# A change to a kernel

A Trainium2 kernel in Tile. Each change is traced through the code before it is run; then its result is given, and at the end why.

## The inputs

From the reference program:

~~~python
D_MODEL = 1024
BATCH = 1
SEQ = 1024
DEPTH = 2
HEAD_DIM = 64
DIFF_HEADS = D_MODEL // (4 * HEAD_DIM)
FOX_HEADS = D_MODEL // (2 * HEAD_DIM)
DIFF_QK = DIFF_HEADS * 2 * HEAD_DIM
DIFF_V = DIFF_HEADS * 2 * HEAD_DIM
FOX_QK = FOX_HEADS * HEAD_DIM
FOX_V = FOX_HEADS * HEAD_DIM
ATTN_IN_SPLIT = (DIFF_QK, DIFF_QK, DIFF_V, FOX_QK, FOX_QK, FOX_V, FOX_HEADS)
ATTN_IN_WIDTH = sum(ATTN_IN_SPLIT)
ATTN_OUT_WIDTH = DIFF_V + FOX_V
Q_BLOCK = 128
FORGET_BIAS_INIT = 3.0
RNN_BLOCK_W = 128
RNN_WIDTH = (4 * D_MODEL // 3) // RNN_BLOCK_W * RNN_BLOCK_W
RNN_BLOCKS = RNN_WIDTH // RNN_BLOCK_W
CONV_WIDTH = 4
RG_C = 8.0
D_FF = 4 * D_MODEL
PLE_DIM = 256
N_ATTN_LAYERS = (DEPTH + 1) // 2
N_REC_LAYERS = DEPTH // 2
NORM_EPS = 1e-6
SUBLN_EPS = 1e-5
kernel_name = "hybrid_diff_fox_rglru_block"
~~~

The reference program's inputs, by name, type and shape:

~~~text
x: float32 [1, 1024, 1024]
p: float32 [2, 1, 1024, 256]
ln_mix_pre: float32 [2, 1024]
ln_mix_post: float32 [2, 1024]
ln_mlp_pre: float32 [2, 1024]
ln_mlp_post: float32 [2, 1024]
mlp_w_up: float32 [2, 1024, 4096]
mlp_w_down: float32 [2, 4096, 1024]
ple_w_proj: float32 [2, 256, 1024]
ple_norm: float32 [2, 1024]
ple_w_gate: float32 [2, 1024, 1024]
attn_w_in: float32 [1, 1024, 3080]
attn_b_forget: float32 [1, 8]
attn_w_out: float32 [1, 1024, 1024]
diff_lambda_q1: float32 [1, 64]
diff_lambda_k1: float32 [1, 64]
diff_lambda_q2: float32 [1, 64]
diff_lambda_k2: float32 [1, 64]
diff_subln: float32 [1, 128]
rec_w_in: float32 [1, 1024, 2560]
rec_conv_w: float32 [1, 4, 1280]
rec_conv_b: float32 [1, 1280]
rec_wx: float32 [1, 10, 128, 128]
rec_bx: float32 [1, 1280]
rec_wa: float32 [1, 10, 128, 128]
rec_ba: float32 [1, 1280]
rec_a_param: float32 [1, 1280]
rec_w_out: float32 [1, 1280, 1024]
~~~

## The kernel

This version passes the check below.

~~~python
import math
from contextlib import ExitStack
import concourse.bass as bass
import concourse.tile as tile
from concourse import bass_utils, mybir
from concourse.masks import make_identity
from concourse._compat import with_exitstack
F32 = mybir.dt.float32
F32R = mybir.dt.float32r
BF16 = mybir.dt.bfloat16
AF = mybir.ActivationFunctionType
ALU = mybir.AluOpType
PSUM = bass.MemoryType.PSUM
DRAM = bass.MemoryType.DRAM
P = 128
S = 1024
D = 1024
NT = S // P
KB = D // P
HD = 64
DH = 4
FH = 8
PD = 256
FF = 4096
RW = 1280
RB = RW // P
EPS = 1e-6
SUB_EPS = 1e-5
LAM_INIT = 0.8 - 0.6 * math.exp(-0.3 * 0)
NEG = -1.0e30
BIG = 3.0e38
WE = 1056
LEAD = 6
NPRE = 4
NLEAD = 8
@with_exitstack
def tile_hybrid_trunk(
    ctx: ExitStack,
    tc: tile.TileContext,
    x, p, ln_mix_pre, ln_mix_post, ln_mlp_pre, ln_mlp_post, mlp_w_up, mlp_w_down,
    ple_w_proj, ple_norm, ple_w_gate, attn_w_in, attn_b_forget, attn_w_out,
    diff_lambda_q1, diff_lambda_k1, diff_lambda_q2, diff_lambda_k2, diff_subln,
    rec_w_in, rec_conv_w, rec_conv_b, rec_wx, rec_bx, rec_wa, rec_ba,
    rec_a_param, rec_w_out,
    out,
    stop_after=None,
):
    nc = tc.nc
    def f32(ap):
        return ap.bitcast(F32)
    const = ctx.enter_context(tc.tile_pool(name="const", bufs=1))
    dram = ctx.enter_context(tc.tile_pool(name="dram", bufs=1, space=DRAM))
    upool = ctx.enter_context(tc.tile_pool(name="upool", bufs=1))
    wpool = ctx.enter_context(tc.tile_pool(name="wpool", bufs=3))
    rpool = ctx.enter_context(tc.tile_pool(name="rpool", bufs=4))
    ps = ctx.enter_context(tc.tile_pool(name="ps", bufs=2, space=PSUM))
    ident = const.tile([P, P], F32, name="ident")
    make_identity(nc, ident)
    nhalf = const.tile([P, 1], F32, name="nhalf")
    nc.vector.memset(nhalf, -0.5)
    one1 = const.tile([P, 1], F32, name="one1")
    nc.vector.memset(one1, 1.0)
    def row_tile():
        return rpool.tile([P, D], F32, name="row")
    u_h = [upool.tile([P, KB, 512], F32R, name=f"uh{t}") for t in range(2)]
    u_l = [upool.tile([P, KB, 512], F32R, name=f"ul{t}") for t in range(2)]
    hD = [dram.tile([P, D], F32, name=f"hD{t}") for t in range(NT)]
    eD = [[dram.tile([P, D], F32, name=f"eD{l}_{t}") for t in range(NT)] for l in range(2)]
    def bank(tag):
        return ps.tile([P, 512], F32, name=tag, bufs=2 if tag == "tp" else 1)
    turn_ = [0]
    def any_bank():
        turn_[0] += 1
        return bank(("mm", "tp", "av", "tp")[turn_[0] % 4])
    def split(dst_h, dst_l, src):
        nc.scalar.copy(out=dst_h, in_=src)
        nc.vector.tensor_tensor(out=dst_l, in0=src, in1=f32(dst_h), op=ALU.subtract)
    class W:
        pass
    wslots = [(wpool, "wA", 3)] * 3
    wcount = [0]
    def stage(src, a, n):
        raw = wpool.tile([P, WE], F32, name="wraw", bufs=2)
        pool, tag, nb = wslots[wcount[0] % len(wslots)]
        wcount[0] += 1
        wh = pool.tile([P, WE], F32R, name=tag + "h", bufs=nb)
        wl = pool.tile([P, WE], F32R, name=tag + "l", bufs=nb)
        tot = a * n
        nc.sync.dma_start(out=raw[:, :tot].rearrange("p (a n) -> p a n", n=n), in_=src)
        split(wh[:, :tot], wl[:, :tot], raw[:, :tot])
        w = W()
        w.h = wh[:, :tot].rearrange("p (a n) -> p a n", n=n)
        w.l = wl[:, :tot].rearrange("p (a n) -> p a n", n=n)
        return w
    def stage_k(wap, k0, nk, c0, ncol):
        src = wap[k0 * P:(k0 + nk) * P, c0:c0 + ncol].rearrange("(k q) c -> q k c", q=P)
        return stage(src, nk, ncol)
    def stage_row(wap, r0):
        return stage_k(wap, r0, 1, 0, D)
    def mm3(dst, lh, ll, rh, rl, start, stop):
        nc.tensor.matmul(dst, lh, rh, start=start, stop=False)
        nc.tensor.matmul(dst, lh, rl, start=False, stop=False)
        nc.tensor.matmul(dst, ll, rh, start=False, stop=stop)
    def feat_group(dst, w, th):
        for kb in range(KB):
            mm3(dst, w.h[:, kb, :], w.l[:, kb, :], u_h[th][:, kb, :], u_l[th][:, kb, :],
                kb == 0, kb == KB - 1)
    def tok_group(dst, tb, pick, kbs=range(KB), lhs=None, start=True, stop=True):
        th, j = divmod(tb, 4)
        sl = slice(j * P, (j + 1) * P)
        for kb in kbs:
            if lhs is None:
                lh, ll = u_h[th][:, kb, sl], u_l[th][:, kb, sl]
            else:
                lh, ll = lhs(kb, th, sl)
            rh, rl = pick(kb)
            mm3(dst, lh, ll, rh, rl, start and kb == kbs[0], stop and kb == kbs[-1])
    def rms(small, junk, src, n=D, eps=EPS, scale=1.0):
        ss = small.tile([P, 1], F32, name="ss", bufs=4)
        nc.scalar.activation(out=junk, in_=src, func=AF.Square, scale=scale, accum_out=ss)
        ms = small.tile([P, 1], F32, name="ms", bufs=4)
        nc.gpsimd.tensor_scalar(out=ms, in0=ss, scalar1=1.0 / n, scalar2=eps,
                                op0=ALU.mult, op1=ALU.add)
        rs = small.tile([P, 1], F32, name="rs", bufs=4)
        nc.gpsimd.tensor_tensor(out=rs, in0=ms, in1=nhalf, op=ALU.pow)
        return rs
    def scale_gain(dst, src, rs, g):
        nc.vector.scalar_tensor_tensor(out=dst, in0=src, scalar=rs, in1=g,
                                       op0=ALU.mult, op1=ALU.mult)
    def to_u(tb, n):
        th, j = divmod(tb, 4)
        for hf in range(2):
            tp = any_bank()
            for q in range(4):
                kb = hf * 4 + q
                nc.tensor.transpose(tp[:, q * P:(q + 1) * P], n[:, kb * P:(kb + 1) * P], ident)
            dh = u_h[th][:, hf * 4:(hf + 1) * 4, j * P:(j + 1) * P]
            dl = u_l[th][:, hf * 4:(hf + 1) * 4, j * P:(j + 1) * P]
            split(dh, dl, tp.rearrange("p (k t) -> p k t", t=P))
    pend = []
    def to_u_later(tb, n):
        pend.append((tb, n))
    def need_u(tbs):
        todo = [q for q in pend if q[0] in tbs]
        pend[:] = [q for q in pend if q[0] not in tbs]
        for tb, n in todo:
            to_u(tb, n)
    def drain(keep):
        need_u([q[0] for q in pend[:max(0, len(pend) - keep)]])
    def bcast_row(dst, row):
        nc.sync.dma_start(out=dst, in_=row.broadcast_to(list(dst.shape)))
    def log_sigmoid(dst, z, work):
        shp = list(z.shape)
        def t(n):
            return work.tile(shp, F32, name=f"ls_{n}")
        az, e, d, t1, t2, acc = t("az"), t("e"), t("d"), t("t1"), t("t2"), t("acc")
        nc.vector.scalar_tensor_tensor(out=az, in0=z, scalar=-1.0, in1=z, op0=ALU.mult, op1=ALU.max)
        nc.scalar.activation(out=e, in_=az, func=AF.Exp, scale=-1.0)
        nc.vector.tensor_scalar(out=d, in0=e, scalar1=2.0, scalar2=None, op0=ALU.add)
        nc.vector.reciprocal(out=d, in_=d)
        nc.vector.tensor_tensor(out=t1, in0=e, in1=d, op=ALU.mult)
        nc.vector.tensor_tensor(out=t2, in0=t1, in1=t1, op=ALU.mult)
        nc.vector.memset(acc, 1.0 / 17.0)
        for k in range(15, 0, -2):
            nc.vector.tensor_tensor(out=acc, in0=acc, in1=t2, op=ALU.mult)
            nc.vector.tensor_scalar(out=acc, in0=acc, scalar1=1.0 / k, scalar2=None, op0=ALU.add)
        nc.vector.tensor_tensor(out=acc, in0=acc, in1=t1, op=ALU.mult)
        nc.vector.tensor_scalar(out=d, in0=z, scalar1=0.0, scalar2=None, op0=ALU.min)
        nc.vector.scalar_tensor_tensor(out=dst, in0=acc, scalar=-2.0, in1=d, op0=ALU.mult, op1=ALU.add)
    cols = const.tile([P, 81], F32, name="cols")
    lsp = const.tile([P, RB], F32, name="lsp")
    nlsp = const.tile([P, RB], F32, name="nlsp")
    bfg = const.tile([P, FH], F32, name="bfg")
    neglam = const.tile([P, 1], F32, name="neglam")
    CW, CB, BX, BA, AP_, SUB = 0, 40, 50, 60, 70, 80
    rows = const.tile([81, P], F32, name="rows")
    def load_small():
        nc.sync.dma_start(out=rows[0:40, :], in_=rec_conv_w[0].rearrange("j (n q) -> (j n) q", q=P))
        for off, ap in ((CB, rec_conv_b), (BX, rec_bx), (BA, rec_ba), (AP_, rec_a_param)):
            nc.sync.dma_start(out=rows[off:off + RB, :], in_=ap[0].rearrange("(n q) -> n q", q=P))
        nc.sync.dma_start(out=rows[80:81, :], in_=diff_subln)
    def setup_small(work):
        tp = bank("tp")
        nc.tensor.transpose(tp[:, 0:81], rows, ident[0:81, 0:81])
        nc.scalar.copy(out=cols, in_=tp[:, 0:81])
        log_sigmoid(lsp, cols[:, AP_:AP_ + RB], work)
        nc.vector.tensor_scalar(out=lsp, in0=lsp, scalar1=8.0, scalar2=None, op0=ALU.mult)
        nc.vector.tensor_scalar(out=nlsp, in0=lsp, scalar1=-1.0, scalar2=None, op0=ALU.mult)
        nc.vector.tensor_scalar(out=cols[:, SUB:SUB + 1], in0=cols[:, SUB:SUB + 1],
                                scalar1=1.0 - LAM_INIT, scalar2=None, op0=ALU.mult)
        tmp = work.tile([P, 512], F32, name="st", bufs=2)
        lv = tmp[:, 0:4 * HD].rearrange("p (a d) -> p a d", d=HD)
        for i, ap in enumerate((diff_lambda_q1, diff_lambda_k1, diff_lambda_q2, diff_lambda_k2)):
            bcast_row(lv[:, i, :], ap)
        pr = tmp[:, 256:256 + HD]
        ls = tmp[:, 384:386]
        for i in range(2):
            nc.vector.tensor_tensor_reduce(out=pr, in0=lv[:, 2 * i, :], in1=lv[:, 2 * i + 1, :],
                                           scale=1.0, scalar=0.0, op0=ALU.mult, op1=ALU.add,
                                           accum_out=ls[:, i:i + 1])
        nc.scalar.activation(out=ls, in_=ls, func=AF.Exp)
        nc.vector.tensor_tensor(out=neglam, in0=ls[:, 1:2], in1=ls[:, 0:1], op=ALU.subtract)
        nc.vector.tensor_scalar(out=neglam, in0=neglam, scalar1=-LAM_INIT, scalar2=None, op0=ALU.add)
    def ple_setup(layer, work, pt_tag=("pt", 2), ph_tag="pth_", pl_tag="ptl_", hl_bufs=2, own=None):
        wt, g_ = [], []
        def weights():
            if own is None:
                g_.append(wpool.tile([P, WE], F32, name="wraw", bufs=2)[:, 0:D])
            else:
                g_.append(work.tile([P, D], F32, name="gx", bufs=3))
            bcast_row(g_[0], ple_norm[layer:layer + 1, :])
            for r in range(2):
                if own is None:
                    w = stage_row(ple_w_proj[layer], r)
                    wt.append((w.h[:, 0, :], w.l[:, 0, :]))
                else:
                    wh, wl = own()
                    rw = wpool.tile([P, WE], F32, name="wraw", bufs=2)
                    nc.sync.dma_start(out=rw[:, 0:D], in_=ple_w_proj[layer, r * P:(r + 1) * P, :])
                    split(wh, wl, rw[:, 0:D])
                    wt.append((wh, wl))
        ready = {}
        def prep(tb):
            if not wt:
                weights()
            pt = work.tile([P, PD], F32, name=pt_tag[0], bufs=pt_tag[1])
            nc.sync.dma_start(out=pt, in_=p[layer, 0, tb * P:(tb + 1) * P, :])
            tp = bank("tp")
            for q in range(2):
                nc.tensor.transpose(tp[:, q * P:(q + 1) * P], pt[:, q * P:(q + 1) * P], ident)
            ph = work.tile([P, PD], F32R, name=ph_tag, bufs=hl_bufs)
            pl = work.tile([P, PD], F32R, name=pl_tag, bufs=hl_bufs)
            split(ph, pl, tp[:, 0:PD])
            ready[tb] = (ph, pl)
        def one(tb):
            if tb not in ready:
                prep(tb)
            ph, pl = ready.pop(tb)
            acc = ps.tile([P, D], F32, name="sc")
            for nh in range(2):
                cs = slice(nh * 512, (nh + 1) * 512)
                for k in range(2):
                    ks = slice(k * P, (k + 1) * P)
                    mm3(acc[:, cs], ph[:, ks], pl[:, ks], wt[k][0][:, cs], wt[k][1][:, cs],
                        k == 0, k == 1)
            e = row_tile()
            rs = rms(work, e, acc)
            scale_gain(e, acc, rs, g_[0])
            nc.sync.dma_start(out=eD[layer][tb], in_=e)
        return prep, one
    def mixer_attention(woD):
        qD = [dram.tile([P, S], F32, name=f"qD{b}") for b in range(8)]
        kD = [dram.tile([P, S], F32, name=f"kD{b}") for b in range(8)]
        vD = [dram.tile([S, 256], F32, name=f"vD{b}") for b in range(4)]
        oD = [dram.tile([P, S], F32, name=f"oD{b}") for b in range(8)]
        offs = [P * (q * (q + 1)) // 2 for q in range(NT + 1)]
        frD = dram.tile([FH, offs[NT]], F32, name="frD")
        w_in = attn_w_in[0]
        with ExitStack() as cx:
            at = cx.enter_context(tc.tile_pool(name="at", bufs=1))
            zt = at.tile([P, NT, FH], F32, name="zt")
            upfront = [True]
            def feat_tile(c0, dst, scale):
                ws = []
                def group(th):
                    if not ws:
                        ws.append(stage_k(w_in, 0, KB, c0, P))
                    acc = any_bank() if upfront[0] else bank("mm")
                    need_u(range(th * 4, th * 4 + 4))
                    feat_group(acc, ws[0], th)
                    st = at.tile([P, 512], F32, name="st", bufs=2)
                    nc.scalar.mul(out=st, in_=acc, mul=scale)
                    nc.sync.dma_start(out=dst[:, th * 512:(th + 1) * 512], in_=st)
                return [lambda th=th: group(th) for th in range(2)]
            def tok_chunk(c0, dst, extra=0, ws=None):
                n = 256 + extra
                ws = [] if ws is None else ws
                def group(tb):
                    if not ws:
                        ws.extend(stage_k(w_in, 4 * i, 4, c0, n) for i in range(2))
                    acc = any_bank() if upfront[0] else bank("mm")
                    need_u([tb])
                    tok_group(acc[:, 0:n], tb,
                              lambda kb: (ws[kb // 4].h[:, kb % 4, :], ws[kb // 4].l[:, kb % 4, :]))
                    st = at.tile([P, 512], F32, name="st", bufs=2)
                    nc.scalar.copy(out=st[:, 0:256], in_=acc[:, 0:256])
                    nc.sync.dma_start(out=dst[tb * P:(tb + 1) * P, :], in_=st[:, 0:256])
                    if extra:
                        nc.vector.tensor_tensor(out=zt[:, tb, :], in0=acc[:, 256:n], in1=bfg, op=ALU.add)
                return [lambda tb=tb: group(tb) for tb in range(NT)]
            def load_dup(src, m):
                d = row_tile()
                for hf in range(2):
                    nc.sync.dma_start(out=d[hf * HD:(hf + 1) * HD, :], in_=src[m * HD:(m + 1) * HD, :])
                return d
            def load_map(blk, m):
                kd = load_dup(kD[blk], m)
                kh = at.tile([P, S], F32R, name="kh", bufs=3)
                kl = at.tile([P, S], F32R, name="kl", bufs=3)
                nc.scalar.copy(out=kh, in_=kd)
                nc.gpsimd.tensor_tensor(out=kl, in0=kd, in1=f32(kh), op=ALU.subtract)
                qd = load_dup(qD[blk], m)
                qs = at.tile([P, S], F32R, name="qs", bufs=3)
                nc.scalar.copy(out=qs, in_=qd)
                nc.gpsimd.tensor_tensor(out=qs[HD:P, :], in0=qd[HD:P, :], in1=f32(qs[HD:P, :]),
                                        op=ALU.subtract)
                return kh, kl, qs
            def load_v(c, c0):
                vr = row_tile().rearrange("q (k e) -> q k e", e=P)
                nc.sync.dma_start(out=vr, in_=vD[c].rearrange("(k q) e -> q k e", q=P)[:, :, c0:c0 + P])
                return vr
            def softmax(mp, qb, bias):
                kh, kl, qs = mp
                w = (qb + 1) * P
                sps = ps.tile([P, D], F32, name="sc")
                ql = qs[:, qb * P:(qb + 1) * P]
                for c0 in range(0, w, 512):
                    c1 = min(w, c0 + 512)
                    nc.tensor.matmul(sps[:, c0:c1], ql, kh[:, c0:c1], start=True, stop=False)
                    nc.tensor.matmul(sps[:, c0:c1], ql, kl[:, c0:c1], start=False, stop=True)
                sn = at.tile([P, S], F32, name="sn", bufs=5)
                nm = at.tile([P, 1], F32, name="nm", bufs=4)
                nc.vector.tensor_tensor_reduce(out=sn[:, :w], in0=sps[:, :w], in1=bias, scale=-1.0,
                                               scalar=BIG, op0=ALU.add, op1=ALU.min, accum_out=nm)
                z = at.tile([P, 1], F32, name="z", bufs=4)
                nc.scalar.activation(out=sn[:, :w], in_=sn[:, :w], func=AF.Exp, scale=-1.0,
                                     bias=nm, accum_out=z)
                r = at.tile([P, 1], F32, name="r", bufs=4)
                nc.vector.reciprocal(out=r, in_=z)
                return sn, r, z
            def attend(g, prob, av, terms):
                def turn(i):
                    tp = bank("tp")
                    n = 512 if i < g else 384
                    blocks = [(2 * i, 0, 0), (2 * i, 1, 1), (2 * i + 1, 0, 2), (2 * i + 1, 1, 3)]
                    if i == g:
                        blocks = [(2 * i, 0, 0), (2 * i, 1, 1), (2 * i + 1, 1, 2)]
                    for kb, j, pos in blocks:
                        nc.tensor.transpose(tp[:, pos * P:(pos + 1) * P],
                                            prob[j][:, kb * P:(kb + 1) * P], ident)
                    th = at.tile([P, 512], F32R, name="pth", bufs=2)
                    tl = at.tile([P, 512], F32R, name="ptl", bufs=2)
                    split(th[:, :n], tl[:, :n], tp[:, :n])
                    return th, tl
                def product(i, pt):
                    for kk in range(2):
                        kb = 2 * i + kk
                        full = not (i == g and kk == 1)
                        rc = slice(kk * 256, kk * 256 + (256 if full else P))
                        oc = slice(0, 256) if full else slice(P, 256)
                        for t, (lh, which) in enumerate(terms):
                            nc.tensor.matmul(av[:, oc], lh[:, kb, :], pt[which][:, rc],
                                             start=(kb == 0 and t == 0),
                                             stop=(kb == 2 * g + 1 and t == len(terms) - 1))
                prev = turn(0)
                for i in range(1, g + 1):
                    cur = turn(i)
                    product(i - 1, prev)
                    prev = cur
                product(g, prev)
            class Diff:
                def __init__(self, h, direct):
                    self.h, self.direct, self.inv = h, direct, {}
                def load(self):
                    h = self.h
                    self.bias = at.tile([P, S], F32, name="bias", bufs=2)
                    slope = 2.0 ** (-8.0 * (h + 1) / DH)
                    nc.gpsimd.iota(self.bias, pattern=[[1, S]], base=-(S - P), channel_multiplier=-1,
                                   allow_small_or_imprecise_dtypes=True)
                    nc.vector.tensor_scalar(out=self.bias, in0=self.bias, scalar1=slope, scalar2=None,
                                            op0=ALU.mult)
                    nc.gpsimd.affine_select(out=self.bias, in_=self.bias, pattern=[[-1, S]],
                                            compare_op=ALU.is_ge, fill=NEG, base=S - P,
                                            channel_multiplier=1)
                    self.mp = [load_map(h, m) for m in range(2)]
                    vr = load_v(h // 2, (h % 2) * P)
                    self.vh = at.tile([P, NT, P], F32R, name="vh")
                    self.vl = at.tile([P, NT, P], F32R, name="vl")
                    split(self.vh, self.vl, vr)
                def scores(self, g):
                    prob = []
                    for j in range(2):
                        qb = 2 * g + j
                        w = (qb + 1) * P
                        b = self.bias[:, S - w:S]
                        p0, r0, z0 = softmax(self.mp[0], qb, b)
                        p1, r1, _ = softmax(self.mp[1], qb, b)
                        c1 = at.tile([P, 1], F32, name="c1", bufs=4)
                        nc.vector.scalar_tensor_tensor(out=c1, in0=r1, scalar=neglam, in1=z0,
                                                       op0=ALU.mult, op1=ALU.mult)
                        nc.vector.scalar_tensor_tensor(out=p0[:, :w], in0=p1[:, :w], scalar=c1,
                                                       in1=p0[:, :w], op0=ALU.mult, op1=ALU.add)
                        prob.append(p0)
                        r0s = at.tile([P, 1], F32, name="r0s", bufs=8)
                        nc.gpsimd.tensor_copy(out=r0s, in_=r0)
                        self.inv[qb] = r0s
                    return prob
                def values(self, g, prob):
                    h = self.h
                    av = bank("av")[:, 0:256]
                    attend(g, prob, av, [(self.vh, 0), (self.vh, 1), (self.vl, 0)])
                    o = at.tile([P, 256], F32, name="ot", bufs=2)
                    nc.scalar.copy(out=o, in_=av)
                    def norm():
                        tq = bank("tp")
                        for j in range(2):
                            nc.tensor.transpose(tq[:, j * P:(j + 1) * P], o[:, j * P:(j + 1) * P], ident)
                        oq = at.tile([P, 256], F32, name="oq", bufs=2)
                        for j in range(2):
                            js = slice(j * P, (j + 1) * P)
                            r0 = self.inv[2 * g + j]
                            rs = rms(at, oq[:, js], tq[:, js], n=P, eps=SUB_EPS, scale=r0)
                            nc.vector.tensor_scalar(out=oq[:, js], in0=tq[:, js], scalar1=rs, scalar2=r0,
                                                    op0=ALU.mult, op1=ALU.mult)
                        def back():
                            tb_ = bank("tp")
                            for j in range(2):
                                nc.tensor.transpose(tb_[:, j * P:(j + 1) * P], oq[:, j * P:(j + 1) * P], ident)
                            sub = cols[:, SUB:SUB + 1]
                            if self.direct:
                                th, cc = divmod(g, 2)
                                cs = slice(cc * 256, (cc + 1) * 256)
                                dh, dl = u_h[th][:, h, cs], u_l[th][:, h, cs]
                                nc.scalar.mul(out=dh, in_=tb_[:, 0:256], mul=sub)
                                nc.vector.scalar_tensor_tensor(out=dl, in0=tb_[:, 0:256], scalar=sub, in1=f32(dh),
                                                               op0=ALU.mult, op1=ALU.subtract)
                            else:
                                of = at.tile([P, 256], F32, name="of", bufs=2)
                                nc.scalar.mul(out=of, in_=tb_[:, 0:256], mul=sub)
                                nc.sync.dma_start(out=oD[h][:, g * 256:(g + 1) * 256], in_=of)
                        later.append(back)
                    later.append(norm)
            class Fox:
                def __init__(self, h):
                    self.h = h
                def load(self):
                    pr, s = divmod(self.h, 2)
                    self.pr, self.s = pr, s
                    self.mn, self.lw = ((slice(0, HD), slice(HD, P)) if s == 0 else
                                        (slice(HD, P), slice(0, HD)))
                    self.mp = load_map(4 + pr, s)
                    vr = load_v(2 + pr // 2, (pr % 2) * P)
                    self.vs = at.tile([P, NT, P], F32R, name="vh" if s == 0 else "vl")
                    split(self.vs[:, :, self.mn], self.vs[:, :, self.lw], vr[:, :, s * HD:(s + 1) * HD])
                def scores(self, g):
                    prob = []
                    for j in range(2):
                        qb = 2 * g + j
                        w = (qb + 1) * P
                        b = at.tile([P, S], F32, name="bias", bufs=2)
                        nc.sync.dma_start(out=b[:, :w],
                                          in_=frD[self.h:self.h + 1, offs[qb]:offs[qb] + w].broadcast_to([P, w]))
                        nc.gpsimd.affine_select(out=b[:, w - P:w], in_=b[:, w - P:w], pattern=[[-1, P]],
                                                compare_op=ALU.is_ge, fill=NEG, base=0,
                                                channel_multiplier=1)
                        pq, r, _ = softmax(self.mp, qb, b[:, :w])
                        nc.vector.tensor_scalar(out=pq[:, :w], in0=pq[:, :w], scalar1=r, scalar2=None,
                                                op0=ALU.mult)
                        prob.append(pq)
                    return prob
                def values(self, g, prob):
                    mn, lw = self.mn, self.lw
                    av = bank("av")[:, 0:256]
                    attend(g, prob, av, [(self.vs, 0), (self.vs, 1)])
                    tmp = at.tile([P, 256], F32, name="ot", bufs=2)
                    nc.scalar.copy(out=tmp[mn, :], in_=av[lw, :])
                    o = at.tile([P, 256], F32, name="of", bufs=2)
                    nc.vector.tensor_tensor(out=o[mn, :], in0=av[mn, :], in1=tmp[mn, :], op=ALU.add)
                    nc.sync.dma_start(out=oD[4 + self.pr][mn, g * 256:(g + 1) * 256], in_=o[mn, :])
            def forget_bias():
                lf = at.tile([P, NT, FH], F32, name="lf")
                log_sigmoid(lf, zt, at)
                fr = row_tile()
                tp = ps.tile([P, D], F32, name="sc")
                for tb in range(NT):
                    nc.tensor.transpose(tp[0:FH, tb * P:(tb + 1) * P], lf[:, tb, :], ident)
                nc.scalar.copy(out=fr[0:FH, :], in_=tp[0:FH, :])
                cum = row_tile()
                nc.vector.tensor_tensor_scan(out=cum[0:FH, :], data0=one1[0:FH, :].to_broadcast([FH, S]),
                                             data1=fr[0:FH, :], initial=0.0, op0=ALU.mult, op1=ALU.add)
                for qb in range(NT):
                    w = (qb + 1) * P
                    rel = at.tile([P, S], F32, name="sn", bufs=5)
                    nc.vector.tensor_scalar(out=rel[0:FH, :w], in0=cum[0:FH, :w], scalar1=-1.0,
                                            scalar2=cum[0:FH, qb * P:qb * P + 1], op0=ALU.mult, op1=ALU.add)
                    nc.sync.dma_start(out=frD[:, offs[qb]:offs[qb] + w], in_=rel[0:FH, :w])
            def reload(blks):
                for b in blks:
                    t = row_tile()
                    nc.sync.dma_start(out=t, in_=oD[b])
                    for th in range(2):
                        cs = slice(th * 512, (th + 1) * 512)
                        split(u_h[th][:, b, :], u_l[th][:, b, :], t[:, cs])
            def feats(blk):
                c = blk * P if blk < 4 else 1536 + (blk - 4) * P
                return feat_tile(c, qD[blk], HD ** -0.5), feat_tile(c + 512, kD[blk], 1.0)
            order = [6, 7, 4, 5, 0, 1, 2, 3]
            heads = {b: [Diff(b, b == 3)] if b < 4 else [Fox(2 * (b - 4) + s) for s in range(2)]
                     for b in order}
            vchunk = {6: (2816, 3, FH), 4: (2560, 2, 0), 0: (1024, 0, 0), 2: (1280, 1, 0)}
            def block_work(blk):
                q, k = feats(blk)
                w = q + k
                if blk in vchunk:
                    c0, i, ex = vchunk[blk]
                    w = w + tok_chunk(c0, vD[i], extra=ex)
                return w
            q, k = feats(6)
            c0, i, ex = vchunk[6]
            gain = at.tile([P, S], F32, name="bias", bufs=2)
            xts = {}
            def load_x(tb):
                xts[tb] = row_tile()
                nc.sync.dma_start(out=xts[tb], in_=x[0, tb * P:(tb + 1) * P, :])
            def norm_x(tb):
                n = at.tile([P, S], F32, name="sn", bufs=5)
                rs = rms(at, n, xts[tb])
                scale_gain(n, xts[tb], rs, gain)
                to_u_later(tb, n)
                if tb + 4 < NT:
                    load_x(tb + 4)
            load_x(0)
            bcast_row(gain, ln_mix_pre[0:1, :])
            load_x(1)
            wv = [stage_k(w_in, 4 * j, 4, c0, 256 + ex) for j in range(2)]
            load_x(2)
            bcast_row(bfg, attn_b_forget)
            load_x(3)
            v = tok_chunk(c0, vD[i], extra=ex, ws=wv)
            norm_x(0)
            norm_x(1)
            need_u([0])
            for tb in range(NT):
                if tb + 2 < NT:
                    norm_x(tb + 2)
                need_u([tb + 1])
                v[tb]()
            load_small()
            for f in [forget_bias] + q + k:
                f()
            upfront[0] = False
            _, ple = ple_setup(0, at, ("st", 2), "pth", "ptl", 2)
            def out_part():
                ws = {}
                def group(nh, tb):
                    if nh not in ws:
                        ws[nh] = [stage_k(attn_w_out[0], 4 + 2 * i, 2, nh * 512, 512) for i in range(2)]
                    acc = bank("mm")
                    tok_group(acc, tb, lambda kb: (ws[nh][(kb - 4) // 2].h[:, kb % 2, :],
                                                   ws[nh][(kb - 4) // 2].l[:, kb % 2, :]), range(4, KB))
                    st = at.tile([P, 512], F32, name="st", bufs=2)
                    nc.scalar.copy(out=st, in_=acc)
                    nc.sync.dma_start(out=woD[tb][:, nh * 512:(nh + 1) * 512], in_=st)
                return [lambda nh=nh, tb=tb: group(nh, tb) for nh in range(2) for tb in range(NT)]
            work_of = {b: block_work(order[n + 1]) if n + 1 < len(order) else
                       out_part() + [lambda tb=tb: ple(tb) for tb in range(NT)]
                       for n, b in enumerate(order)}
            work_of[2].append(lambda: reload((4, 5, 6, 7)))
            units = [(b, hd, g) for b in order for hd in heads[b] for g in ((3, 2, 1, 0) if b == 3 else range(4))]
            left = {b: len([1 for u in units if u[0] == b]) for b in order}
            later = []
            loaded = set()
            def ensure(hd):
                if id(hd) not in loaded:
                    loaded.add(id(hd))
                    hd.load()
            ensure(units[0][1])
            setup_small(at)
            probs = {0: units[0][1].scores(0)}
            for i, (blk, hd, g) in enumerate(units):
                work = work_of[blk]
                def fill(frac):
                    k = math.ceil(len(work) / max(1, left[blk] - 1) * frac)
                    for _ in range(min(k, len(work))):
                        work.pop(0)()
                if left[blk] == 1:
                    fill(1e9)
                if i + 1 < len(units):
                    _, nhd, ng = units[i + 1]
                    ensure(nhd)
                    probs[i + 1] = nhd.scores(ng)
                fill(0.5)
                run, later[:] = later[:], []
                for f in run:
                    f()
                hd.values(g, probs.pop(i))
                fill(1.0)
                left[blk] -= 1
                if blk == 3 and left[blk] == 2:
                    reload((0, 1, 2))
            for _ in range(2):
                run, later[:] = later[:], []
                for f in run:
                    f()
    def mixer_recurrent(hyD):
        w_in = rec_w_in[0]
        HALO = 3
        with ExitStack() as cx:
            rp = cx.enter_context(tc.tile_pool(name="rp", bufs=1))
            p1, g1 = ple_setup(1, rp, own=lambda: [rp.tile([P, S], F32R, name=t, bufs=2) for t in ("xh", "xl")])
            def col(off, n):
                return cols[:, off + n:off + n + 1]
            def special(**kw):
                ins = nc.scalar.activation(**kw)
                tc.stamp_issue_order_token(ins.ins, "rec_act")
            for c in range(RB // 2):
                blks = (2 * c, 2 * c + 1)
                final = c == RB // 2 - 1
                ys, xcs, xhs, gxs, gas, a_s = {}, {}, {}, {}, {}, {}
                wxr = {n: stage_k(w_in, 0, KB, RW + n * P, P) for n in blks}
                xrs = {n: rp.tile([P, HALO + S], F32, name="xr", bufs=2) for n in blks}
                order = [(n, th) for th in range(2) for n in blks] if c == 0 else \
                        [(n, th) for n in blks for th in range(2)]
                for n, th in order:
                    if th == 0:
                        nc.vector.memset(xrs[n][:, 0:HALO], 0.0)
                    if c == 0 and th == 1 and n == blks[0]:
                        for tb in range(NPRE):
                            g1(tb)
                    need_u(range(th * 4, th * 4 + 4))
                    acc = any_bank()
                    feat_group(acc, wxr[n], th)
                    nc.scalar.copy(out=xrs[n][:, HALO + th * 512:HALO + (th + 1) * 512], in_=acc)
                if c == 0:
                    for tb in range(NPRE, NT):
                        g1(tb)
                for n in blks:
                    xr = xrs[n]
                    xc = rp.tile([P, S], F32, name="xc", bufs=2)
                    nc.scalar.activation(out=xc, in_=xr[:, HALO:HALO + S], func=AF.Identity,
                                         scale=col(CW + 3 * RB, n), bias=col(CB, n))
                    for j in range(3):
                        nc.vector.scalar_tensor_tensor(out=xc, in0=xr[:, j:j + S], scalar=col(CW + j * RB, n),
                                                       in1=xc, op0=ALU.mult, op1=ALU.add)
                    xcs[n] = xc
                    xh = rp.tile([P, S], F32R, name="xh", bufs=2)
                    xl = rp.tile([P, S], F32R, name="xl", bufs=2)
                    split(xh, xl, xc)
                    xhs[n] = (xh, xl)
                def gate(n):
                    w = stage_k(w_in, 0, KB, n * P, P)
                    y = rp.tile([P, S], F32, name="y", bufs=3)
                    for th in range(2):
                        acc = any_bank()
                        feat_group(acc, w, th)
                        special(out=y[:, th * 512:(th + 1) * 512], in_=acc, func=AF.Gelu_apprx_tanh)
                    ys[n] = y
                def block_gates(n):
                    wg = rp.tile([P, 2 * P], F32, name="wg", bufs=2)
                    nc.sync.dma_start(out=wg[:, 0:P], in_=rec_wx[0, n])
                    nc.sync.dma_start(out=wg[:, P:2 * P], in_=rec_wa[0, n])
                    wgh = rp.tile([P, 2 * P], F32R, name="wgh", bufs=2)
                    wgl = rp.tile([P, 2 * P], F32R, name="wgl", bufs=2)
                    split(wgh, wgl, wg[:, 0:2 * P])
                    gx = rp.tile([P, S], F32, name="gx", bufs=3)
                    ga = rp.tile([P, S], F32, name="ga", bufs=2)
                    xh, xl = xhs[n]
                    for i, (dst, boff) in enumerate(((gx, BX), (ga, BA))):
                        acc = ps.tile([P, D], F32, name="sc")
                        ks = slice(i * P, (i + 1) * P)
                        for th in range(2):
                            cs = slice(th * 512, (th + 1) * 512)
                            mm3(acc[:, cs], wgh[:, ks], wgl[:, ks], xh[:, cs], xl[:, cs], True, True)
                        special(out=dst, in_=acc, func=AF.Sigmoid, bias=col(boff, n))
                    gxs[n], gas[n] = gx, ga
                if final:
                    block_gates(blks[0])
                    gate(blks[0])
                    gate(blks[1])
                    block_gates(blks[1])
                else:
                    later_gate = [blks[1]]
                    y0 = blks[0]
                    w0 = stage_k(w_in, 0, KB, y0 * P, P)
                    y = rp.tile([P, S], F32, name="y", bufs=3)
                    accs = []
                    for th in range(2):
                        acc = any_bank()
                        feat_group(acc, w0, th)
                        accs.append(acc)
                    block_gates(blks[0])
                    block_gates(blks[1])
                    for th in range(2):
                        special(out=y[:, th * 512:(th + 1) * 512], in_=accs[th], func=AF.Gelu_apprx_tanh)
                    ys[y0] = y
                    for n in later_gate:
                        gate(n)
                for n in blks:
                    a = rp.tile([P, S], F32, name="a", bufs=2)
                    special(out=a, in_=gas[n], func=AF.Exp, scale=lsp[:, n:n + 1])
                    special(out=gas[n], in_=gas[n], func=AF.Tanh, scale=nlsp[:, n:n + 1])
                    a_s[n] = a
                    m2 = rp.tile([P, S], F32, name="m2", bufs=1)
                    nc.scalar.activation(out=m2, in_=a, func=AF.Square)
                    nc.vector.scalar_tensor_tensor(out=gas[n], in0=m2, scalar=1.0, in1=gas[n],
                                                   op0=ALU.add, op1=ALU.mult)
                    nc.vector.tensor_tensor(out=gxs[n], in0=gxs[n], in1=xcs[n], op=ALU.mult)
                hss = {}
                for n in blks:
                    special(out=gas[n], in_=gas[n], func=AF.Sqrt)
                    nc.vector.memset(gas[n][:, 0:1], 1.0)
                    nc.vector.tensor_tensor(out=gxs[n], in0=gxs[n], in1=gas[n], op=ALU.mult)
                    hs = row_tile()
                    nc.vector.tensor_tensor_scan(out=hs, data0=a_s[n], data1=gxs[n], initial=0.0,
                                                 op0=ALU.mult, op1=ALU.add)
                    hss[n] = hs
                    if not final:
                        nc.vector.tensor_tensor(out=hs, in0=hs, in1=ys[n], op=ALU.mult)
                        nc.sync.dma_start(out=hyD[n], in_=hs)
                if final:
                    for n in blks:
                        nc.vector.tensor_tensor(out=hss[n], in0=hss[n], in1=ys[n], op=ALU.mult)
                        for th in range(2):
                            cs = slice(th * 512, (th + 1) * 512)
                            split(u_h[th][:, n - KB, :], u_l[th][:, n - KB, :], hss[n][:, cs])
            for n in range(RB - KB, KB):
                t = rp.tile([P, HALO + S], F32, name="xr", bufs=2)[:, 0:S]
                nc.sync.dma_start(out=t, in_=hyD[n])
                for th in range(2):
                    cs = slice(th * 512, (th + 1) * 512)
                    split(u_h[th][:, n, :], u_l[th][:, n, :], t[:, cs])
    class Main:
        def __init__(self, mp):
            self.mp = mp
            self.acc = [mp.tile([P, D], F32, name=f"acc{t}") for t in range(NT)]
            wslots.extend([(mp, "wB", 2)] * 2)
            wcount[0] = 0
        def gain(self, row):
            g = self.mp.tile([P, D], F32, name="gain", bufs=2)
            bcast_row(g, row)
            return g
        def hrow(self, src=None):
            t = row_tile()
            if src is not None:
                nc.sync.dma_start(out=t, in_=src)
            return t
        def post(self, tb, g, src):
            h = self.hrow(src)
            junk = self.mp.tile([P, 512], F32, name="r", bufs=2).bitcast(BF16)
            a = self.acc[tb]
            rs = rms(self.mp, junk, a)
            scale_gain(a, a, rs, g)
            nc.gpsimd.tensor_tensor(out=h, in0=h, in1=a, op=ALU.add)
            return h
        def pre(self, tb, g, h):
            a = self.acc[tb]
            rs = rms(self.mp, a, h)
            scale_gain(a, h, rs, g)
            to_u_later(tb, a)
        def tok_product(self, wap, kbs, evac, lhs=None, lead=0):
            for nh in range(2):
                w = {kb // 2: stage_k(wap, kb, 2, nh * 512, 512) for kb in kbs[::2]}
                def pick(kb):
                    return w[kb // 2].h[:, kb % 2, :], w[kb // 2].l[:, kb % 2, :]
                begun = {}
                if lead and nh == 0:
                    for tb in range(NLEAD):
                        if tb < 4:
                            begun[tb] = any_bank()
                        else:
                            if tb % 2 == 0:
                                pair = ps.tile([P, D], F32, name="sc")
                            begun[tb] = pair[:, (tb % 2) * 512:(tb % 2 + 1) * 512]
                        tok_group(begun[tb], tb, pick, kbs[:lead], lhs, stop=False)
                for tb in range(NT):
                    if tb in begun:
                        acc = begun[tb]
                        tok_group(acc, tb, pick, kbs[lead:], lhs, start=False)
                    else:
                        acc = any_bank()
                        if nh == 0:
                            need_u([tb])
                        tok_group(acc, tb, pick, kbs, lhs)
                    if nh == 1:
                        drain(1)
                    evac(tb, nh, acc)
        def mlp(self, layer, done, ths=(0, 1)):
            NSC = FF // 512
            for c in range(NSC):
                hid, ws = {}, {}
                order = [(fb, th) for fb in range(4) for th in range(2)]
                if c == 0:
                    order = [(fb, th) for th in ths for fb in range(4)]
                for fb, th in order:
                    if fb not in ws:
                        ws[fb] = stage_k(mlp_w_up[layer], 0, KB, c * 512 + fb * P, P)
                    if c == 0:
                        need_u(range(th * 4, th * 4 + 4))
                    acc = any_bank()
                    feat_group(acc, ws[fb], th)
                    r = self.mp.tile([P, 512], F32, name="r", bufs=2)
                    hh = self.mp.tile([P, 512], F32R, name="hh", bufs=8)
                    hl = self.mp.tile([P, 512], F32R, name="hl", bufs=8)
                    nc.scalar.activation(out=r, in_=acc, func=AF.Relu)
                    nc.scalar.activation(out=hh, in_=r, func=AF.Square)
                    nc.vector.tensor_tensor(out=acc, in0=r, in1=r, op=ALU.mult)
                    nc.vector.tensor_tensor(out=hl, in0=acc, in1=f32(hh), op=ALU.subtract)
                    hid[fb, th] = (hh, hl)
                wd = [stage_row(mlp_w_down[layer], c * 4 + k) for k in range(4)]
                for tb in range(NT):
                    th, j = divmod(tb, 4)
                    sl = slice(j * P, (j + 1) * P)
                    acc = ps.tile([P, D], F32, name="sc")
                    for nh in range(2):
                        cs = slice(nh * 512, (nh + 1) * 512)
                        for k in range(4):
                            hh, hl = hid[k, th]
                            mm3(acc[:, cs], hh[:, sl], hl[:, sl], wd[k].h[:, 0, cs], wd[k].l[:, 0, cs],
                                k == 0, k == 3)
                    if c == 0:
                        nc.vector.tensor_copy(out=self.acc[tb], in_=acc)
                    else:
                        nc.vector.tensor_tensor(out=self.acc[tb], in0=acc, in1=self.acc[tb], op=ALU.add)
                    if c == NSC - 1:
                        drain(1)
                        done(tb)
        def mlp_and_ple(self, layer, last, ths=(0, 1)):
            g1 = self.gain(ln_mlp_post[layer:layer + 1, :])
            def after_mlp(tb):
                h = self.post(tb, g1, hD[tb])
                nc.sync.dma_start(out=hD[tb], in_=h)
                to_u_later(tb, h)
            self.mlp(layer, after_mlp, ths)
            g2 = None if last else self.gain(ln_mix_pre[layer + 1:layer + 2, :])
            def gate(tb, nh, acc):
                cs = slice(nh * 512, (nh + 1) * 512)
                a = self.acc[tb]
                e = self.mp.tile([P, 512], F32, name="hh", bufs=8)
                h = self.mp.tile([P, 512], F32, name="hl", bufs=8)
                nc.sync.dma_start(out=e, in_=eD[layer][tb][:, cs])
                nc.sync.dma_start(out=h, in_=hD[tb][:, cs])
                sg = self.mp.tile([P, 512], F32, name="r", bufs=2)
                nc.scalar.activation(out=sg, in_=acc, func=AF.Sigmoid)
                nc.vector.tensor_tensor(out=e, in0=e, in1=sg, op=ALU.mult)
                nc.vector.tensor_tensor(out=a[:, cs], in0=h, in1=e, op=ALU.add)
                if last:
                    nc.sync.dma_start(out=out[0, tb * P:(tb + 1) * P, cs], in_=a[:, cs])
                elif nh == 1:
                    nc.sync.dma_start(out=hD[tb], in_=a)
                    n = self.hrow()
                    rs = rms(self.mp, n, a)
                    scale_gain(n, a, rs, g2)
                    to_u_later(tb, n)
            self.tok_product(ple_w_gate[layer], range(KB), gate)
        def mix_out_split(self, layer, wap, src, part):
            g1 = self.gain(ln_mix_post[layer:layer + 1, :])
            g2 = self.gain(ln_mlp_pre[layer:layer + 1, :])
            w = [[stage_k(wap, 2 * i, 2, nh * 512, 512) for i in range(2)] for nh in range(2)]
            for tb in (4, 5, 6, 7, 0, 1, 2, 3):
                for nh in range(2):
                    cs = slice(nh * 512, (nh + 1) * 512)
                    pt = self.mp.tile([P, 512], F32, name="hh", bufs=8)
                    nc.sync.dma_start(out=pt, in_=part[tb][:, cs])
                    acc = any_bank()
                    tok_group(acc, tb, lambda kb: (w[nh][kb // 2].h[:, kb % 2, :], w[nh][kb // 2].l[:, kb % 2, :]),
                              range(4))
                    nc.vector.tensor_tensor(out=self.acc[tb][:, cs], in0=acc, in1=pt, op=ALU.add)
                drain(2)
                h = self.post(tb, g1, src(tb))
                nc.sync.dma_start(out=hD[tb], in_=h)
                self.pre(tb, g2, h)
        def mix_out(self, layer, wap, kbs, src, lhs=None):
            g = []
            def after(tb, nh, acc):
                nc.scalar.copy(out=self.acc[tb][:, nh * 512:(nh + 1) * 512], in_=acc)
                if not g:
                    g.extend(self.gain(ln[layer:layer + 1, :]) for ln in (ln_mix_post, ln_mlp_pre))
                if nh == 1:
                    h = self.post(tb, g[0], src(tb))
                    nc.sync.dma_start(out=hD[tb], in_=h)
                    self.pre(tb, g[1], h)
            self.tok_product(wap, kbs, after, lhs=lhs, lead=LEAD)
    woD = [dram.tile([P, D], F32, name=f"woD{t}") for t in range(NT)]
    mixer_attention(woD)
    with tc.tile_pool(name="main0", bufs=1) as mp:
        m = Main(mp)
        m.mix_out_split(0, attn_w_out[0], lambda tb: x[0, tb * P:(tb + 1) * P, :], woD)
        m.mlp_and_ple(0, False, (1, 0))
        del wslots[3:]
    hyD = [dram.tile([P, S], F32, name=f"hyD{n}") for n in range(RB)]
    mixer_recurrent(hyD)
    with tc.tile_pool(name="main1", bufs=1) as mp:
        m = Main(mp)
        extra = {}
        def spilled(n, th):
            if (n, th) not in extra:
                t = m.hrow(hyD[n])
                for i in range(2):
                    hh = mp.tile([P, 512], F32R, name="hh", bufs=8)
                    hl = mp.tile([P, 512], F32R, name="hl", bufs=8)
                    split(hh, hl, t[:, i * 512:(i + 1) * 512])
                    extra[n, i] = (hh, hl)
            return extra[n, th]
        def lhs(kb, th, sl):
            if kb < RB - KB:
                return [t[:, sl] for t in spilled(kb, th)]
            return u_h[th][:, kb % KB, sl], u_l[th][:, kb % KB, sl]
        m.mix_out(1, rec_w_out[0], list(range(2, RB)) + [0, 1], lambda tb: hD[tb], lhs=lhs)
        m.mlp_and_ple(1, True)
_INS = ['x', 'p', 'ln_mix_pre', 'ln_mix_post', 'ln_mlp_pre', 'ln_mlp_post', 'mlp_w_up', 'mlp_w_down',
        'ple_w_proj', 'ple_norm', 'ple_w_gate', 'attn_w_in', 'attn_b_forget', 'attn_w_out',
        'diff_lambda_q1', 'diff_lambda_k1', 'diff_lambda_q2', 'diff_lambda_k2', 'diff_subln',
        'rec_w_in', 'rec_conv_w', 'rec_conv_b', 'rec_wx', 'rec_bx', 'rec_wa', 'rec_ba',
        'rec_a_param', 'rec_w_out']
_OUTS = [((1, 1024, 1024), 'float32')]
def kernel(**inputs):
    import numpy as _np
    import concourse.bacc as _bacc
    import concourse.tile as _tile
    from concourse import mybir as _mybir
    from concourse.bass_utils import run_bass_kernel_spmd as _run
    nc = _bacc.Bacc("TRN2", target_bir_lowering=False, num_devices=1)
    arrays, args = {}, []
    for name in _INS:
        a = _np.ascontiguousarray(inputs[name])
        arrays[f"in_{name}_dram"] = a
        args.append(nc.dram_tensor(f"in_{name}_dram", a.shape, _mybir.dt.from_np(a.dtype), kind="ExternalInput").ap())
    for i, (shape, dtype) in enumerate(_OUTS):
        dt = _mybir.dt.from_np(_np.dtype(dtype))
        args.append(nc.dram_tensor(f"out_{i}_dram", shape, dt, kind="ExternalOutput").ap())
    with _tile.TileContext(nc, schedule_with_timeline_sim=True) as tc:
        tile_hybrid_trunk(tc, *args)
    r = _run(nc, [arrays], core_ids=[0])
    got = tuple(r.results[0][f"out_{i}_dram"] for i in range(len(_OUTS)))
    return got[0]
~~~

## The check

Each version is built for the chip and then run in the instruction-level simulator with its race detector on. The run must end, and the outputs must be finite and agree with the reference within bounds. A version can fail by a data race, a semaphore race, a deadlock, NaN or inf, wrong values, a read of memory that it has not written, or a refusal by the build. The simulator fills memory that was never written with NaN and refuses most reads of bytes that still belong to an earlier tile. Tile gives a tile its slot at its first write; tiles of one tag take their slots in the order in which the code first writes them, while other ready work may be reordered; a deadlock over slots is found when the kernel is built.

## Change 1, to the kernel above

~~~diff
--- before.py
+++ after.py
@@ -553,7 +553,7 @@
                     nc.sync.dma_start(out=woD[tb][:, nh * 512:(nh + 1) * 512], in_=st)
                 return [lambda nh=nh, tb=tb: group(nh, tb) for nh in range(2) for tb in range(NT)]
             work_of = {b: block_work(order[n + 1]) if n + 1 < len(order) else
-                       out_part() + [lambda tb=tb: ple(tb) for tb in range(NT)]
+                       (lambda A, B: A[:8] + B + A[8:])(out_part(), [lambda tb=tb: ple(tb) for tb in range(NT)])
                        for n, b in enumerate(order)}
             work_of[2].append(lambda: reload((4, 5, 6, 7)))
             units = [(b, hd, g) for b in order for hd in heads[b] for g in ((3, 2, 1, 0) if b == 3 else range(4))]
~~~

### Trace

1. There is one hunk, in `work_of`. The last block's list changes from `out_part()` followed by eight `ple(tb)` calls to `A[:8] + B + A[8:]`. It touches the issue order around the tags `wraw` (2 slots), `wAh`/`wAl` (3), `st` (2), `pth`/`ptl` (2), `row` (4), `ss`/`ms`/`rs` (4) and the PSUM tags `mm`, `tp`, `sc`. No shape, operand or index changes.

2. Python first. The conditional expression calls the inline lambda only in its `else` arm, so only for n = 7, b = 3. `out_part()` lists nh outermost, so A[:8] is nh=0 for tb 0..7 and A[8:] is nh=1 for tb 0..7. `tb=tb` and `nh=nh` bind early. All 16 groups share one `ws` dict, and `if nh not in ws` stages each half once. The total is still 24 closures, each called once.

3. Run `fill` over block 3, whose units are g = 3, 2, 1, 0.
 - left=4: ceil(24/3·0.5)=4 gives A0..A3; then ceil(20/3)=7 gives A4..A7 and ple 0..2.
 - left=3: ceil(13/2·0.5)=4 gives ple 3..6; then ceil(9/2)=5 gives ple 7 and A8..A11. `left` becomes 2 and `reload((0, 1, 2))` runs.
 - left=2: ceil(4·0.5)=2 gives A12, A13; then 2 gives A14, A15.
 - left=1: the list is empty and nothing is popped.

 So four nh=1 groups now follow `reload((0, 1, 2))`.

4. Can those groups read overwritten data? `out_part` passes `range(4, KB)`, so it reads `u_h[th][:, 4..7, sl]`. The reload writes `u_h[th][:, b, :]` for b = 0, 1, 2, and `back` writes `u_h[th][:, h, cs]` with h = 3. Blocks 4..7 come from `reload((4, 5, 6, 7))`, the last entry of `work_of[2]`, forced out by `fill(1e9)` when left==1, before any block-3 work. No block index overlaps, so the groups see the intended bytes.

5. Weight slots, `wAh`/`wAl`. ws[0] takes two, say s0 and s1. The first ple calls `weights()`: r=0 takes s2, and r=1 needs s0, whose last reader is A7, already issued. ws[1] is staged at A8. Its first tile needs s1, also finished at A7; its second needs s2 or s0, held by `wt` until ple 7, also earlier in the code. Every wait points backward. The ple weights are not called for again after ple 7, so taking their slots loses nothing.

6. `wraw` is the tight one: `g_` occupies one of two slots from ple 0 until the last `scale_gain(e, acc, rs, g_[0])`. Does anything need both slots meanwhile? r=0 and r=1 pass through the other slot in turn, each freed by its `split`. If the scheduler pulls ws[1]'s first raw load forward, it takes that same other slot and frees it after its split into the slot freed by A7. The second raw load may then sit in the slot, waiting for a `wA` slot until ple 7. Ple 7 needs no further `wraw` or `wA` tile, so it can finish. No cycle forms. Other stagings in this stretch: none, since `Diff.load` for h=3 used `row` tiles and ran in `ensure` before the block's fills.

7. Interleaving with attention. `fill` runs between calls, never inside `attend`, so the two live `pth`/`ptl` pairs there do not overlap in program order with ple's pair; `one` pops its pair and consumes it in its matmuls. `pt` and the group's `st` share two slots, each freed by its transposes or its DMA. `rms` tiles are consumed inside each call.

8. PSUM: `sc` is two slots of two banks, `tp` two banks, `mm` one, `av` one, totalling eight, unchanged. Ple's `acc` uses two halves of 512 fp32, each its own bank, and starts each with `k == 0`. A group's `mm` accumulator starts at kb=4 by `kb == kbs[0]`. The Trainium skill says a first matmul clears has_written over its whole bank; each accumulation here has a bank alone, so no partial sum is lost.

9. Consumers: `woD[tb]` columns nh·512 are read only in `mix_out_split`, and `eD[0][tb]` only in `gate`, both after `mixer_attention`. Every piece is still written, since step 3 empties the list before the last unit's `values`.

10. Weighing up: the riskiest new access is ws[1] staging behind the ple weights and the held gain in `wraw`; `if not wt: weights()` makes those a single early allocation whose readers all precede A8. The arithmetic is unchanged. The forecast is a pass, the residual risk being slot behaviour under reordering.

Verdict before the run: it passes the check (chance of passing: 94 in 100).

### Result

The version passed the check.

## Why change 1 passed

A near version deadlocked:

~~~text
DeadlockException: Deadlock detected!
Tile mm_6775 (needed by I-6776, InstMatmult from kernel.py::101) is waiting for a slot of tag 'mm' (without tag= or offset=, a tile's tag is its name) of pool 'ps' (bufs=1); all of that tag's slots are held by mm_6759.
Tile wraw_7132 (needed by I-7135, InstDMACopy from kernel.py::89) is waiting for a slot of tag 'wraw' (without tag= or offset=, a tile's tag is its name) of pool 'wpool' (bufs=2); all of that tag's slots are held by wraw_6523, wraw_6753.
[cut]
~~~

From that version to this one:

~~~diff
--- before.py
+++ after.py
@@ -554,5 +554,5 @@
                 return [lambda nh=nh, tb=tb: group(nh, tb) for nh in range(2) for tb in range(NT)]
             work_of = {b: block_work(order[n + 1]) if n + 1 < len(order) else
-                       (lambda A, B: B[:4] + A[:8] + B[4:] + A[8:])(out_part(), [lambda tb=tb: ple(tb) for tb in range(NT)])
+                       (lambda A, B: A[:8] + B + A[8:])(out_part(), [lambda tb=tb: ple(tb) for tb in range(NT)])
                        for n, b in enumerate(order)}
             work_of[2].append(lambda: reload((4, 5, 6, 7)))
~~~

The easiest place to break was the three `wA` slots. `weights()` keeps two of them, plus one of two `wraw` slots for `g_`, until ple 7; each half of `out_part` needs two. `A[:8] + B + A[8:]` stages the nh=0 half first. The second ple weight therefore waits only for A7, the last reader of `ws[0]`, already earlier in the code, and `ws[1]` waits only for groups and ple calls that precede A8.

The near version put `B[:4]` before `A[:8]`. The ple weights then held two `wA` slots while group A0 staged its pair, leaving one. The second raw tile stayed in `wraw`, since its `split` had no `wA` slot until ple 7, placed after A7. Ple 4 could not overtake: its `pt` uses tag `st`, behind the groups' `st` tiles. The message fits: `wraw_6523` is likely `g_`, `wraw_6753` likely the stuck second load, and `mm_6759` likely A0's unfinished accumulator, blocking `mm_6775`. The message is cut and names no `wA` tile.

The deciding rule, first writes of one tag in code order over a fixed slot count, comes from the check's text; the counts come from the code. The starting kernel was protected by placing all of `out_part()` before the ple calls.

On a chip. No chip run of this version is shown, and a pass in the simulator leaves that open.

The trace in hindsight. The forecast was right. Steps 5 and 6 decided it: they ran the three `wA` slots and two `wraw` slots through the new order and showed each wait pointing backward. Step 4 is wrong in one detail: `fill(1e9)` does not force out `reload((4, 5, 6, 7))`. `work_of[2]` has five entries, popped 1 then 2 at left=4 and 1 then 1 at left=3, so the reload runs at left=3 and the list is already empty at left==1. It still precedes all block-3 work, so the step's conclusion holds. Recounted: 24 closures; 4 then 7, 4 then 5, 2 then 2; four groups, A12 to A15, after `reload((0, 1, 2))`; eight PSUM banks. The pass settles for the simulator the doubt left in step 10 about slots under reordering. Step 5 did not test the opposite order, where ple weights come before the first half; the near version supplies that. No step rested on left-out lines.

To carry over. When moving work that keeps weight slots across several calls, count its held slots plus those of every staging placed between its first and last call, and check that no tile needed for that staging waits for a reader placed later in the code.
